# A change to a kernel

A Trainium2 kernel in Tile. Each change is traced through the code before it is run; then its result is given, and at the end why.

## The inputs

From the reference program:

~~~python
D_MODEL = 2048
BATCH = 1
SEQ = 512
DEPTH = 1
PLE_DIM = 256
HEAD_DIM = 128
ATTN_HEADS = 8
RET_HEADS = 8
ATTN_WIDTH = ATTN_HEADS * HEAD_DIM
RET_WIDTH = RET_HEADS * HEAD_DIM
MIX_WIDTH = ATTN_WIDTH + RET_WIDTH
IN_COLS = 3 * ATTN_WIDTH + 4 * RET_WIDTH
D_FF = -(-(8 * D_MODEL) // (3 * 256)) * 256
MOBA_BLOCK = 256
MOBA_TOPK = 3
MOBA_Q_CHUNK = 32
RET_CHUNK = 128
ROPE_THETA = 10000.0
RMS_EPS = 1e-6
NEG_INF = -1e30
kernel_name = "hymba_moba_retnet_hybrid_layer"
_drawn_inputs = setup_inputs
def setup_inputs(seed: int = 0) -> dict:
    key = jax.random.key(seed)
    ks = jax.random.split(key, 20)
    f32 = jnp.float32
    nrm = lambda k, shape, fan: jax.random.normal(k, shape, f32) * (fan ** -0.5)
    gain = lambda k, shape: 1.0 + 0.05 * jax.random.normal(k, shape, f32)
    return {
        "x": jax.random.normal(ks[0], (BATCH, SEQ, D_MODEL), f32),
        "p": jax.random.normal(ks[1], (DEPTH, BATCH, SEQ, PLE_DIM), f32),
        "g_mix": gain(ks[2], (DEPTH, D_MODEL)),
        "w_in": nrm(ks[3], (DEPTH, D_MODEL, IN_COLS), D_MODEL),
        "q_norm": gain(ks[4], (DEPTH, HEAD_DIM)),
        "k_norm": gain(ks[5], (DEPTH, HEAD_DIM)),
        "g_ret": gain(ks[6], (DEPTH, RET_WIDTH)),
        "w_o": nrm(ks[7], (DEPTH, MIX_WIDTH, D_MODEL), MIX_WIDTH),
        "g_ffn": gain(ks[8], (DEPTH, D_MODEL)),
        "w_gate": nrm(ks[9], (DEPTH, D_MODEL, D_FF), D_MODEL),
        "w_up": nrm(ks[10], (DEPTH, D_MODEL, D_FF), D_MODEL),
        "w_down": nrm(ks[11], (DEPTH, D_FF, D_MODEL), D_FF),
        "g_ple": gain(ks[12], (DEPTH, D_MODEL)),
        "w_ple_gate": nrm(ks[13], (DEPTH, D_MODEL, D_MODEL), D_MODEL),
        "b_ple_gate": 0.01 * jax.random.normal(ks[14], (DEPTH, D_MODEL), f32),
        "w_ple_proj": nrm(ks[15], (DEPTH, PLE_DIM, D_MODEL), PLE_DIM),
    }
def setup_inputs(seed=0):
    import zlib
    import numpy as np
    out = dict(_drawn_inputs(seed))
    spreads = {}
    factors = {'q_norm': 8.0, 'k_norm': 8.0, 'g_ret': 2.746, 'g_ple': 23.881, 'b_ple_gate': 200.0}
    for name, (base, spread) in spreads.items():
        noise = np.random.default_rng([zlib.crc32(name.encode()), seed]).standard_normal(out[name].shape)
        drawn = base * np.exp(spread * noise) if base else spread * noise
        out[name] = __import__('jax').numpy.asarray(drawn.astype(out[name].dtype))
    for name, factor in factors.items():
        out[name] = (out[name] * factor).astype(out[name].dtype)
    return out
~~~

## The kernel

This version passes the check below. Parts that the changes do not touch are left out, as marked.

~~~python
import math
from contextlib import ExitStack
import numpy as np
import concourse.bass as bass
import concourse.tile as tile
from concourse import mybir
from concourse._compat import with_exitstack
F32 = mybir.dt.float32
F32R = mybir.dt.float32r
BF16 = mybir.dt.bfloat16
AF = mybir.ActivationFunctionType
ALU = mybir.AluOpType
AX = mybir.AxisListType
P = 128
T = 512
D = 2048
NB = T // P
NC = D // P
NS = D // 512
HD = 128
NPAIR = 4
DFF = 5632
FS = DFF // 512
EPS = 1e-6
NEG = -1e30
SCALE = 1.0 / math.sqrt(HD)
@with_exitstack
def layer_kernel(ctx, tc, x, xT, pT, g_mix, wqk, w_vg, qk_norm, g_ret, w_ow, g_ffn,
                 w_gu, w_dn, g_ple, w_pl, b_pg, w_pp,
                 ident_c, rope_c, ropeT_c, decay_c, mask_c, out):
    nc = tc.nc
    PSUM = bass.MemoryType.PSUM
    def pool(name, bufs=1, side="left", **kw):
        return tc.tile_pool(name=name, bufs=bufs, side=side, reuse_waits="tile", **kw)
    consts = ctx.enter_context(tc.tile_pool(name="consts", bufs=1))
    stat = ctx.enter_context(tc.tile_pool(name="stat", bufs=4))
    rawq = ctx.enter_context(tc.tile_pool(name="rawq", bufs=4))
    wq = ctx.enter_context(tc.tile_pool(name="wq", bufs=3))
    tp_p = ctx.enter_context(tc.tile_pool(name="tp_p", bufs=2, space=PSUM))
    dram = ctx.enter_context(tc.tile_pool(name="dram", bufs=1, space=bass.MemoryType.DRAM))
    def split(H, L, src, scale=None):
        if scale is None:
            nc.scalar.activation(H, src, AF.Copy)
            nc.vector.tensor_tensor(L, src, H.bitcast(F32), op=ALU.subtract)
        else:
# ... lines 46 to 55 stand in the diff
        nc.vector.tensor_tensor(o, a, b, op=ALU.add)
    def power(dst, src, n):
        nc.gpsimd.tensor_tensor(dst, src, neghalf[:, :1].to_broadcast([P, n]), op=ALU.pow)
    def rstd_of(ssq, r):
        nc.vector.tensor_reduce(r, ssq, axis=AX.X, op=ALU.add)
        nc.vector.tensor_scalar(r, r, 1.0 / D, EPS, op0=ALU.mult, op1=ALU.add)
        power(r, r, NB)
# ... lines 63 to 69 stand in the diff
    gm = consts.tile([P, NC], F32)
    gf = consts.tile([P, NC], F32)
    gp = consts.tile([P, NC], F32)
    gr = consts.tile([P, 8], F32)
    nc.vector.memset(neghalf, -0.5)
    nc.scalar.dma_start(gm, g_mix)
    ssq = [stat.tile([P, NB, NS], F32, name=f"ssq{i}", bufs=1) for i in range(3)]
    rstd = [stat.tile([P, NB], F32, name=f"rstd{i}", bufs=1) for i in range(3)]
    ORDER = ["1", "5", "6", "3", "7", "2", "4"]
    def kept(name, n):
        return {p: dram.tile([P, n + 2 if p == "4" and n == 4 else n, 2, 256], F32R, name=f"{name}_{p}")
                for p in ORDER}
    KG = [8, 8, 6]
    s_mix = kept("mix", 8)
    s_h2 = kept("h2", 4)
    s_a = [kept(f"a{i}", n) for i, n in enumerate(KG)]
    s_h3 = kept("h3", 4)
    xd = [[dram.tile([P, NS, T], F32, name=f"x{i}_{b}") for b in range(NB)] for i in range(4)]
    ppd = [dram.tile([P, NS, T], F32, name=f"pp_{b}") for b in range(NB)]
    vd = [dram.tile([P, NB, 2, 1024], F32R, name=f"v_{i}") for i in range(2)]
    sgd = dram.tile([P, NB, 1024], F32, name="sg")
    BANK = {"1": "X", "5": "Z", "6": "Y", "3": "Z", "7": "Y", "2": "X", "4": "Y"}
# ... lines 92 to 97 left out
    pools = {}
    def later(n, fn):
        due.setdefault(now[0] + n, []).append(fn)
    def run(before=lambda i: None):
        i = -3
        while i < len(steps) or due:
            now[0] = i
            before(i)
            for n, act in ((2, "extract"), (3, "add"), (0, "multiply")):
                if 0 <= i + n < len(steps):
                    g, p, u = steps[i + n]
                    getattr(g, act)(p, u)
            for fn in due.pop(i, []):
                fn()
            i += 1
        steps.clear()
    def ev_tile(tag, bufs=2, shape=(P, T), name=None, dt=F32):
        return pools["ev"].tile(list(shape), dt, name=name or tag, tag=tag, bufs=bufs)
    def factors(a0, a1, sink):
        lo, hi = slice(0, 256), slice(256, 512)
        t = [ev_tile("t", 2, (P, 2, 256)) for _ in range(2)]
        s1, s2, s3, s4 = t[0][:, 0], t[0][:, 1], t[1][:, 0], t[1][:, 1]
        made = {"1": a0[:, lo], "5": s1, "6": s2, "3": s4, "7": s3, "2": a1[:, lo], "4": a1[:, hi]}
        first = {"5": lambda: sub(s1, a0[:, hi], a1[:, hi]), "6": lambda: sub(s2, a0[:, lo], s1),
                 "3": lambda: sub(s4, a1[:, lo], s2), "7": lambda: sub(s3, a1[:, hi], s2)}
        for p in ORDER:
            if p in first:
                first[p]()
            H, L, end = sink(p)
# ... lines 127 to 136 left out
    def factor_tile(p):
        return pools.get("s" + p, pools["s"]).tile(
            [P, 8, 2, 256], F32R, name="s" + p, tag="s" + p)
# ... lines 140 to 146 left out
    class Group:
        def __init__(self, src, units, tiles, evac, order=None, after=lambda p: None, ready=lambda p, u: None):
# ... lines 149 to 154 left out
        def load(self, q, u):
            t = rawq.tile([P, 2, T], F32, name="raw", tag={"11": "l1", "12": "bd"}.get(q, "c"))
            nc.sync.dma_start(t, self.src(int(q[0]) - 1, int(q[1]) - 1, self.units[u]))
            self.raw[q, u] = t
        def load_next(self, q, u):
            if self.next is not None:
                n, m = len(self.units), len(self.next.units)
                for v in [u] + (list(range(n, m)) if u == n - 1 else []):
                    if v < m:
                        self.next.load(q, v)
        def add(self, p, u):
            r = lambda q: self.raw[q, u]
            if p == "5":
                plus(r("11"), r("11"), r("12"))
            elif p == "6":
                plus(r("11"), r("11"), r("22"))
            elif p == "7":
                plus(r("12"), r("12"), r("22"))
                self.load("21", u)
            elif p == "4":
                plus(r("11"), r("11"), r("21"))
                self.load_next("22", u)
        def extract(self, p, u):
            wh = wq.tile([P, 2, T], F32R, name="wh", tag="wh")
            wl = wq.tile([P, 2, T], F32R, name="wl", tag="wl")
            split(wh, wl, self.raw[SOURCE[p], u])
            self.w[p, u] = wh, wl
            if p == "4":
                self.load_next("11", u)
            elif p == "7":
                self.load_next("12", u)
            self.ready(p, u)
        def multiply(self, p, u):
            wh, wl = self.w.pop((p, u))
# ... lines 189 to 195 stand in the diff
            for b in range(2):
                at = slice(b * P, (b + 1) * P)
                for c in range(2):
                    s = self.tiles[p][:, 2 * u + c]
                    mm3(self.bank[k][b], s[:, 0, at], s[:, 1, at], wh[:, c, :], wl[:, c, :],
                        first and c == 0, last and c == 1, p in "237")
            if last:
                self.after(p)
                self.evac(self, p)
    def chained(groups):
        for a, b in zip(groups, groups[1:]):
            a.next = b
        for q in ("11", "12", "22"):
            for u in range(len(groups[0].units)):
                groups[0].load(q, u)
    def evacuate(finish, ahead=None):
        def evac(g, p):
            X, Y, Z = (g.bank.get(k) for k in "XYZ")
            quarter = QUARTER.get(p)
            early = [ahead(*quarter, b) if quarter and ahead else None for b in range(2)]
            def go():
                if p == "1":
                    g.e1 = [ev_tile("e1") for _ in range(2)]
                elif p == "5":
                    g.e5 = [ev_tile("e5") for _ in range(2)]
                elif p == "6":
                    g.v = [ev_tile("v") for _ in range(2)]
                for b in range(2):
                    if p == "1":
                        nc.scalar.activation(g.e1[b], X[b], AF.Copy)
                    elif p == "5":
                        nc.scalar.activation(g.e5[b], Z[b], AF.Copy)
                    elif p == "6":
                        sub(g.v[b], Y[b], g.e1[b])
                    elif p == "3":
                        plus(g.v[b], Z[b], g.v[b])
                        finish(*quarter, b, g.v[b], early[b])
                    elif p == "7":
                        sub(g.e1[b], Y[b], g.e1[b])
                        plus(g.e5[b], g.e5[b], g.e1[b])
                        finish(*quarter, b, g.e5[b], early[b])
                    elif p == "2":
                        finish(*quarter, b, X[b], early[b])
                    elif p == "4":
                        sub(g.e1[b], Y[b], g.e1[b])
                        finish(*quarter, b, g.e1[b], early[b])
            later(1 if p == "5" else 2, go)
        return evac
# ... lines 244 to 250 stand in the diff
        a1 = ev_tile("A")
        if gain is None:
            nc.scalar.activation(a1, tps[1], AF.Copy)
            factors(tps[0], a1, sink)
        else:
            a0 = ev_tile("A")
            nc.scalar.activation(a0, tps[0], AF.Copy, scale=gain(k0))
            nc.scalar.activation(a1, tps[1], AF.Copy, scale=gain(k0 + 1))
            factors(a0, a1, sink)
    def residual(n, i, units, old, new, turn):
        outs = {}
        def ahead(th, nh, b):
            t = ev_tile("g", 4, name="xin")
            nc.sync.dma_start(t, old(2 * th + b, 2 * n + nh))
            return t
        def finish(th, nh, b, part, t):
# ... lines 267 to 269 left out
            plus(o, part, t)
# ... lines 271 to 274 left out
            sq = ev_tile("A", name="sq")
            nc.scalar.activation(sq, o, AF.Square, accum_out=ssq[j][:, tb, s:s + 1])
            outs[tb, nh] = o
            if len([k for k in outs if k[1] == nh]) < NB:
                return
            for u in range(2):
# ... lines 281 to 285 left out
                wait = 1 + 2 * u if n == 0 else units - 2 + u if nh else 1 + u
# ... lines 287 to 293 left out
    h_ctx = ctx.enter_context(ExitStack())
# ... lines 295 to 311 left out
    idle = tp_p.tile([P, T], F32, name="tp", tag="tp")
    for _ in range(10):
        nc.tensor.matmul(idle, zeros[:, :P], zeros, start=True, stop=True)
    class Plain:
# ... lines 316 to 318 left out
        def load(self, u):
            self.raw[u] = rawq.tile([P, 2, T], F32, name="raw", tag="l1" if u < 4 else "c")
            nc.sync.dma_start(self.raw[u], wqk[0, u])
        def add(self, p, u):
            pass
        def extract(self, p, u):
            self.w[u] = [wq.tile([P, 2, T], F32R, name=n, tag=n) for n in ("wh", "wl")]
            split(*self.w[u], self.raw[u])
        def multiply(self, p, u):
            if u == 0:
                self.acc = [pools["chain"].tile([P, T], F32, name=k, tag=k) for k in ("Y0", "Y1", "Z0", "Z1")]
            wh, wl = self.w.pop(u)
            for b in range(NB):
                at = slice(b * P, (b + 1) * P)
# ... lines 333 to 337 left out
        def evac(self):
            for b in range(NB):
                t = ev_tile("o", 4, name="z0")
                nc.scalar.activation(t, self.acc[b], AF.Copy)
                nc.sync.dma_start(zd[b], t)
# ... lines 343 to 347 left out
        nc.scalar.activation(t, t, AF.Copy, scale=gm[:, k:k + 1])
        return t
    def first_factors(k):
# ... lines 351 to 353 left out
        s1, s2, s3, s4 = t[0][:, 0], t[0][:, 1], t[1][:, 0], t[1][:, 1]
# ... lines 355 to 362 left out
    def values(i):
        def finish(th, nh, b, part, _):
            tb = 2 * th + b
            H = ev_tile("o", 4, name="vH", dt=F32R)
            L = ev_tile("o", 4, name="vL", dt=F32R)
# ... lines 368 to 382 left out
    nc.sync.dma_start(ident, ident_c)
    nc.sync.dma_start(gf, g_ffn)
    nc.sync.dma_start(gp, g_ple)
    nc.sync.dma_start(gr, g_ret)
    def beside(i):
        if -2 <= i < NC // 2 - 2:
            for k in (2 * i + 4, 2 * i + 5):
                t = h_chunk(k)
                split(h[:, k, 0, :], h[:, k, 1, :], t)
            first.load(i + 2)
        if 2 <= i < 2 + NC // 2:
            first_factors(i - 2)
        for at, q in ((2, "11"), (3, "12"), (6, "22")):
            if i == at:
                for u in range(4):
                    groups[0].load(q, u)
        if 7 <= i < 23:
            b, s = divmod(i - 7, NS)
            t = ev_tile("o", 4, name="xn")
            nc.sync.dma_start(t, x[b * P:(b + 1) * P, s * T:(s + 1) * T])
            sq = ev_tile("o", 4, name="sq")
            nc.scalar.activation(sq, t, AF.Square, accum_out=ssq[0][:, b, s:s + 1])
        elif i == 23:
            rstd_of(ssq[0], rstd[0])
    run(beside)
    s_ctx.close()
    ev_ctx.close()
    chain_ctx.close()
# ... lines 411 to 456 stand in the diff
    nc.sync.dma_start(tab[0], rope_c)
    nc.sync.dma_start(mask, mask_c)
    nc.sync.dma_start(gain, bass.AP(tensor=qk_norm.tensor, offset=qk_norm.offset,
                                    ap=[[0, P], [HD, 2], [1, HD]]))
    rstd1 = rstd[0]
    rstd1sq = stat.tile([P, NB], F32, name="rstd1sq", bufs=1)
    nc.vector.tensor_tensor(rstd1sq, rstd1, rstd1, op=ALU.mult)
    def load_ropeT():
        t = ap.tile([P, 2, T], F32, name="ropeT", tag="rope")
        nc.sync.dma_start(t, ropeT_c)
        bc = rp_tile("bc")
        nc.scalar.activation(bc, over_partitions(rstd1), AF.Copy)
        nc.vector.tensor_tensor(t, t, bc[:, None, :].to_broadcast([P, 2, T]), op=ALU.mult)
        tab[0] = t
    def qk_pair():
        H = ap.tile([P, T], F32R, name="qkH", tag="qkH", bufs=4)
        L = ap.tile([P, T], F32R, name="qkL", tag="qkL", bufs=4)
        return H, L
    def v_of(i):
        v = ap.tile([P, NB, 2, 256], F32R, name="v", tag="v")
        j = i % NPAIR
        for b in range(NB):
            nc.sync.dma_start(v[:, b].bitcast(F32), vd[i // NPAIR][:, b, :, j * 256:(j + 1) * 256].bitcast(F32))
        return v
    def p_tiles():
        PH = ap.tile([P, 1664], F32R, name="PH", tag="PH")
        PL = ap.tile([P, 1664], F32R, name="PL", tag="PL")
        return PH, PL
    def weighted(v, ps, j):
        PH, PL = ps
        hd = slice(j * HD, (j + 1) * HD)
        o = at_p.tile([P, T], F32, name="at", tag="at")
        for kb in range(NB):
            q0 = min(kb, 2) * P
            at = slice(384 * kb + q0, 384 * kb + T)
            mm3(o[:, q0:], v[:, kb, 0, hd], v[:, kb, 1, hd], PH[:, at], PL[:, at], kb == 0, kb == NB - 1)
        return o
    def qk_attn(i):
        made = []
        def evac(b, acc):
            z = rp_tile("z", (P, 2, 2, HD))
            a4 = acc.rearrange("p (s h d) -> p s h d", s=2, h=2)
            nc.vector.tensor_tensor(z, a4, gain[:, :, None, :].to_broadcast([P, 2, 2, HD]), op=ALU.mult)
            ms = stat.tile([P, 4], F32, name="ms")
            m = rm_tile("m", (P, 4, 2, HD // 2))
            for j in range(4):
                nc.scalar.activation(m[:, j].rearrange("p u e -> p (u e)"), acc[:, j * HD:(j + 1) * HD],
                                     AF.Square, accum_out=ms[:, j:j + 1])
            nc.vector.tensor_scalar(ms, ms, rstd1sq[:, b:b + 1], 1.0 / HD, op0=ALU.mult, op1=ALU.mult)
            nc.vector.tensor_scalar(ms, ms, EPS, None, op0=ALU.add)
            rs = stat.tile([P, 4], F32, name="rs")
            power(rs, ms, 4)
            nc.vector.tensor_scalar(rs, rs, rstd1[:, b:b + 1], None, op0=ALU.mult)
            z3 = z.rearrange("p s h d -> p (s h) d")
            zh = z.rearrange("p s h (u e) -> p (s h) u e", u=2)
            sn = tab[0][:, 1, b, :].rearrange("p (u e) -> p u e", u=2)
            for u in range(2):
                nc.gpsimd.tensor_tensor(m[:, :, u, :], zh[:, :, 1 - u, :],
                                        sn[:, u:u + 1, :].to_broadcast([P, 4, HD // 2]), op=ALU.mult)
            nc.vector.tensor_tensor(z3, z3, tab[0][:, 0, b:b + 1, :].to_broadcast([P, 4, HD]), op=ALU.mult)
            nc.vector.tensor_tensor(z3, z3, m.rearrange("p f u e -> p f (u e)"), op=ALU.add)
            nc.vector.tensor_tensor(z3, z3, rs[:, :, None].to_broadcast([P, 4, HD]), op=ALU.mult)
            made.append(z)
        if i == 0:
            for b in range(NB):
                t = rm_tile("z0")
# ... lines 523 to 567 stand in the diff
            z = rm_tile("zr")
            nc.scalar.activation(z, acc, AF.Copy)
            m = rm_tile("mr")
            half = HD // 2
            nc.scalar.dma_start(m[:half], z[half:])
            nc.scalar.dma_start(m[half:], z[:half])
            cs, sn = tab[0][:, 0, :], tab[0][:, 1, :]
            nc.vector.tensor_tensor(z, z, cs, op=ALU.mult)
            nc.vector.tensor_tensor(m, m, sn, op=ALU.mult)
            nc.vector.tensor_tensor(z, z, m, op=ALU.add)
# ... lines 578 to 656 stand in the diff
        nc.sync.dma_start(raw, pT[k * P:(k + 1) * P, :])
        both = ap.tile([P, 2, T], F32R, name="pT", tag="rope" if k == 0 else "pT")
# ... lines 659 to 667 stand in the diff
            t = rm_tile("pp")
            nc.scalar.activation(t, accs[b], AF.Copy)
# ... lines 670 to 683 stand in the diff
    groups = []
    for n in range(2):
        groups.append(Group(lambda kh, nh, u, n=n: w_ow[n, kh, nh, u], range(4), s_o,
                            residual(n, 0, 4, lambda tb, s: x[tb * P:(tb + 1) * P, s * T:(s + 1) * T],
                                     lambda tb, s: xd[0][tb][:, s], (1, gf, s_h2, s_c)),
                            None if n else in_units(((0, 1, 2), (3,))),
                            reload(s_c, s_h2, 4, turning) if n else lambda p: None))
    def swiglu(j):
        kg = min(j // 4, 2)
        act = {}
        def finish(th, nh, b, part, _):
# ... lines 695 to 699 left out
            s = ev_tile("g", 4) if th == 0 else part
            nc.scalar.activation(s, part, AF.Silu, scale=r)
            a = act[tb]
            nc.vector.scalar_tensor_tensor(a, a, r, s, op0=ALU.mult, op1=ALU.mult)
# ... lines 704 to 708 left out
    for j in range(FS):
        groups.append(Group(lambda kh, nh, u, j=j: w_gu[j, kh, nh, u], range(4), s_c, swiglu(j),
# ... lines 711 to 713 left out
    for kg in range(3):
        for n in range(2):
# ... lines 716 to 718 left out
            groups.append(Group(lambda kh, nh, u, n=n: w_dn[n, kh, nh, u], range(first[kg], first[kg + 1]), s_d[kg],
# ... lines 720 to 723 left out
    def load_bias():
        for s in range(NS):
            t = ev_tile("o", 4, name="bias")
            nc.sync.dma_start(t, bass.AP(tensor=b_pg.tensor, offset=b_pg.offset + s * T, ap=[[0, P], [1, T]]))
            bias_t.append(t)
    def gate(n):
        def ahead(th, nh, b):
            tb, s = 2 * th + b, 2 * n + nh
            t = [ev_tile("g", 4, name="xin"), ev_tile("g", 4, name="pp")]
# ... lines 733 to 735 left out
        def finish(th, nh, b, part, t):
            tb, s = 2 * th + b, 2 * n + nh
            o = ev_tile("A", name="y") if (th, nh) == (0, 0) else part
            nc.vector.scalar_tensor_tensor(o, part, rstd[2][:, tb:tb + 1], bias_t[s], op0=ALU.mult, op1=ALU.add)
            nc.scalar.activation(o, o, AF.Sigmoid)
            nc.vector.tensor_tensor(o, o, t[1], op=ALU.mult)
            plus(o, o, t[0])
            nc.sync.dma_start(out[tb * P:(tb + 1) * P, s * T:(s + 1) * T], o)
        return evacuate(finish, ahead)
    for n in range(2):
        groups.append(Group(lambda kh, nh, u, n=n: w_pl[n, kh, nh, u], range(4), s_e, gate(n),
# ... lines 747 to 753 stand in the diff
    inv_r = np.power(np.float32(10000.0), -np.linspace(0.0, 1.0, HD // 2, dtype=np.float32))
    rope = []
    for inv in (inv_a, inv_r):
        ang = (pos[:, None] * inv.astype(np.float32)[None, :]).astype(np.float64)
        c, s = np.cos(ang), np.sin(ang)
        rope.append(np.stack([np.concatenate([c, c], 1), np.concatenate([-s, s], 1)], 0))
    rel = np.arange(-P, T)[None, :] - np.arange(P)[:, None]
    g = 1.0 - 2.0 ** (-5.0 - np.arange(8))
    decay = np.where(rel[None] >= 0, g[:, None, None] ** np.maximum(rel, 0)[None], 0.0) * HD ** -0.5
    m = np.where(np.arange(P)[None, :] <= np.arange(P)[:, None], 0.0, NEG)
    f = lambda a: np.ascontiguousarray(a, dtype=np.float32)
    return {"ident_c": f(np.eye(P)),
            "rope_c": f(rope[0].reshape(2, NB, P, HD).transpose(2, 0, 1, 3)),
            "ropeT_c": f(rope[1].transpose(2, 0, 1)),
            "decay_c": f(decay), "mask_c": f(m)}
# ... lines 769 to 774 left out
def _layout(x, p, g_mix, w_in, q_norm, k_norm, g_ret, w_o, g_ffn, w_gate, w_up,
# ... lines 776 to 779 left out
    both = lambda a, b: c(np.concatenate([a.reshape(D, NPAIR, 256), b.reshape(D, NPAIR, 256)], 2)).reshape(D, -1)
# ... lines 781 to 794 left out
def kernel(**inputs):
# ... lines 796 to 799 left out
    args, feeds = {}, {}
    for name, a in arrays.items():
        feeds[f"in_{name}"] = a
        args[name] = nc.dram_tensor(f"in_{name}", a.shape, mybir.dt.from_np(a.dtype), kind="ExternalInput").ap()
# ... lines 804 to 808 left out
~~~

## The check

Each version is built for the chip and then run in the instruction-level simulator with its race detector on. The run must end, and the outputs must be finite and agree with the reference within bounds. A version can fail by a data race, a semaphore race, a deadlock, NaN or inf, wrong values, a read of memory that it has not written, or a refusal by the build. The simulator fills memory that was never written with NaN and refuses most reads of bytes that still belong to an earlier tile. Tile gives a tile its slot at its first write; tiles of one tag take their slots in the order in which the code first writes them, while other ready work may be reordered; a deadlock over slots is found when the kernel is built.

## Change 1, to the kernel above

~~~diff
--- before.py
+++ after.py
@@ -46,10 +46,19 @@
             nc.scalar.activation(H, src, AF.Copy, scale=scale)
             nc.vector.scalar_tensor_tensor(L, src, scale, H.bitcast(F32),
                                            op0=ALU.mult, op1=ALU.subtract)
+    in_order = [False]
+    def matmul(*args, **kw):
+        ins = nc.tensor.matmul(*args, **kw)
+        if in_order[0]:
+            tc.keep_in_program_order(ins)
+    def transpose(o, a):
+        ins = nc.tensor.transpose(o, a, ident)
+        if in_order[0]:
+            tc.keep_in_program_order(ins)
     def mm3(o, aH, aL, bH, bL, start, stop, goes_on=False):
-        nc.tensor.matmul(o, aH, bH, start=start, stop=False, skip_group_check=goes_on)
-        nc.tensor.matmul(o, aH, bL, start=False, stop=False, skip_group_check=goes_on)
-        nc.tensor.matmul(o, aL, bH, start=False, stop=stop, skip_group_check=goes_on)
+        matmul(o, aH, bH, start=start, stop=False, skip_group_check=goes_on)
+        matmul(o, aH, bL, start=False, stop=False, skip_group_check=goes_on)
+        matmul(o, aL, bH, start=False, stop=stop, skip_group_check=goes_on)
     def sub(o, a, b):
         nc.vector.tensor_tensor(o, a, b, op=ALU.subtract)
     def plus(o, a, b):
@@ -63,7 +72,7 @@
     def over_partitions(r):
         tp = tp_p.tile([P, T], F32, name="tp", tag="tp")
         for b in range(NB):
-            nc.tensor.transpose(tp[:, b * P:(b + 1) * P], r[:, b:b + 1].to_broadcast([P, P]), ident)
+            transpose(tp[:, b * P:(b + 1) * P], r[:, b:b + 1].to_broadcast([P, P]))
         return tp
     ident = consts.tile([P, P], F32)
     neghalf = consts.tile([P, 1], F32)
@@ -189,7 +198,7 @@
             k = BANK[p]
             first = p in OPENS and self.left[p] == len(self.units)
             if first:
-                self.bank[k] = [pools["chain"].tile([P, T], F32, name=k + str(b), tag=k + str(b))
+                self.bank[k] = [pools.get("chain" + k, pools["chain"]).tile([P, T], F32, name=k + str(b), tag=k + str(b))
                                 for b in range(2)]
             self.left[p] -= 1
             last = self.left[p] == 0
@@ -244,7 +253,7 @@
     def chunk_of(get, k):
         tp = tp_p.tile([P, T], F32, name="tp", tag="tp")
         for b in range(NB):
-            nc.tensor.transpose(tp[:, b * P:(b + 1) * P], get(b)[:, k * P:(k + 1) * P], ident)
+            transpose(tp[:, b * P:(b + 1) * P], get(b)[:, k * P:(k + 1) * P])
         return tp
     def to_factors(get, k0, sink, gain=None):
         tps = [chunk_of(get, k) for k in (k0, k0 + 1)]
@@ -411,46 +420,53 @@
     mix_ctx = ctx.enter_context(ExitStack())
     ap = mix_ctx.enter_context(pool("ap", side="right"))
     pools["ev"] = ev2 = mix_ctx.enter_context(pool("ev_mix", side="right"))
-    acc_p = mix_ctx.enter_context(pool("acc_p", 4, space=PSUM))
-    at_p = mix_ctx.enter_context(pool("at_p", 2, space=PSUM))
+    acc_ctx = ctx.enter_context(ExitStack())
+    acc_p = acc_ctx.enter_context(pool("acc_p", 4, space=PSUM))
+    at_ctx = ctx.enter_context(ExitStack())
+    at_p = at_ctx.enter_context(pool("at_p", 2, space=PSUM, side="right"))
+    in_order[0] = True
+    slot = [0]
+    pieces = {}
+    def at_slot(n, fn):
+        pieces.setdefault(slot[0] + n, []).append(fn)
+    def tick():
+        slot[0] += 1
+        for fn in pieces.pop(slot[0], []):
+            fn()
     def rp_tile(name, shape=(P, T)):
         return ev2.tile(list(shape), F32, name=name, tag="rp", bufs=4)
     def rm_tile(name, shape=(P, T), dt=F32):
         return ev2.tile(list(shape), dt, name=name, tag="rm", bufs=4)
     hT = [(h[:, k, 0, :], h[:, k, 1, :]) for k in range(NC)]
     tags = ["l1", "bd", "c"]
-    def weights(src):
-        tags.append(tags.pop(0))
-        raw = rawq.tile([P, 2, T], F32, name="raw", tag=tags[0])
-        wh = wq.tile([P, 2, T], F32R, name="wh", tag="wh")
-        wl = wq.tile([P, 2, T], F32R, name="wl", tag="wl")
-        nc.sync.dma_start(raw, src)
-        split(wh, wl, raw)
-        return wh, wl
-    def rows(units, evac):
-        accs = [acc_p.tile([P, T], F32, name="acc", tag="acc") for _ in range(NB)]
-        for u, src in enumerate(units):
-            wh, wl = weights(src)
-            for b in range(NB):
-                at = slice(b * P, (b + 1) * P)
-                for c in range(2):
-                    k = 2 * u + c
-                    H, L = hT[k]
-                    mm3(accs[b], H[:, at], L[:, at], wh[:, c, :], wl[:, c, :], k == 0, k == NC - 1)
-        for b in range(NB):
-            evac(b, accs[b])
-    def cols(units, evac):
+    stream = [wqk[i, u] for i in range(1, 2 * NPAIR) for u in range(NC // 2)] + [w_pp[n] for n in range(NS)]
+    ready = []
+    def weights():
+        while stream and len(ready) < 3:
+            tags.append(tags.pop(0))
+            raw = rawq.tile([P, 2, T], F32, name="raw", tag=tags[0])
+            wh = wq.tile([P, 2, T], F32R, name="wh", tag="wh")
+            wl = wq.tile([P, 2, T], F32R, name="wl", tag="wl")
+            nc.sync.dma_start(raw, stream.pop(0))
+            split(wh, wl, raw)
+            ready.append((wh, wl))
+        return ready.pop(0)
+    def projection(rows):
         accs = [acc_p.tile([P, T], F32, name="acc", tag="acc") for _ in range(4)]
-        for u, src in enumerate(units):
-            wh, wl = weights(src)
+        for u in range(NC // 2):
+            wh, wl = weights()
             for f in range(4):
+                if f % 2 == 0:
+                    tick()
                 at = slice(f * P, (f + 1) * P)
                 for c in range(2):
                     k = 2 * u + c
                     H, L = hT[k]
-                    mm3(accs[f], wh[:, c, at], wl[:, c, at], H, L, k == 0, k == NC - 1)
-        for f in range(4):
-            evac(f, accs[f])
+                    if rows:
+                        mm3(accs[f], H[:, at], L[:, at], wh[:, c, :], wl[:, c, :], k == 0, k == NC - 1)
+                    else:
+                        mm3(accs[f], wh[:, c, at], wl[:, c, at], H, L, k == 0, k == NC - 1)
+        return accs
     tab = [ap.tile([P, 2, NB, HD], F32, name="rope", tag="rope")]
     sides = ap.tile([P, 3, P], F32, name="sides", tag="dec")
     mask, gain = sides[:, 0, :], sides[:, 1:, :]
@@ -523,45 +539,56 @@
                 nc.sync.dma_start(t, zd[b])
                 evac(b, t)
         else:
-            rows([wqk[i, u] for u in range(NC // 2)], evac)
+            for b, acc in enumerate(projection(True)):
+                evac(b, acc)
         return made
     def attend(z, v, j):
-        got = []
-        for s in range(2):
-            tp = tp_p.tile([P, T], F32, name="tp", tag="tp")
-            for b in range(NB):
-                nc.tensor.transpose(tp[:, b * P:(b + 1) * P], z[b][:, s, j, :], ident)
-            H, L = qk_pair()
-            split(H, L, tp)
-            got += [H, L]
-        qH, qL, kH, kL = got
-        PH, PL = p_tiles()
-        nc.vector.tensor_scalar(PH[:, 1408:1536], ident, 0.0, None, op0=ALU.mult)
-        nc.vector.tensor_scalar(PL[:, 1408:1536], ident, 0.0, None, op0=ALU.mult)
-        for qb in range(NB):
-            nk = (qb + 1) * P
-            q = slice(qb * P, nk)
-            n = max(nk, 256)
-            s = at_p.tile([P, T], F32, name="at", tag="at")
-            mm3(s[:, :n], qH[:, q], qL[:, q], kH[:, :n], kL[:, :n], True, True)
-            nc.vector.tensor_tensor(s[:, q], s[:, q], mask, op=ALU.add)
-            mx = stat.tile([P, 1], F32, name="mx")
-            nc.vector.tensor_reduce(mx, s[:, :nk], axis=AX.X, op=ALU.max, negate=True)
-            nc.vector.tensor_scalar(mx, mx, SCALE, None, op0=ALU.mult)
-            pt = ap.tile([P, T], F32, name="pt", tag="pt", bufs=2)
-            sm = stat.tile([P, 1], F32, name="sm")
-            nc.scalar.activation(pt[:, :nk], s[:, :nk], AF.Exp, bias=mx, scale=SCALE, accum_out=sm)
-            nc.vector.reciprocal(sm, sm)
-            nc.vector.tensor_scalar(pt[:, :nk], pt[:, :nk], sm, None, op0=ALU.mult)
-            tp = tp_p.tile([P, T], F32, name="tp", tag="tp")
-            for kb in range(qb + 1):
-                nc.tensor.transpose(tp[:, kb * P:(kb + 1) * P], pt[:, kb * P:(kb + 1) * P], ident)
-            blocks = lambda t: t.rearrange("p (k c) -> p k c", c=P)[:, qb:4 * qb + 1:3, :]
-            split(blocks(PH), blocks(PL), tp[:, :nk].rearrange("p (k c) -> p k c", c=P))
-        o = weighted(v, (PH, PL), j)
-        a = ev_tile("A", name="o")
-        nc.scalar.activation(a, o, AF.Copy)
-        return a
+        got, pts, ps = [], {}, []
+        def turned():
+            for s in range(2):
+                tp = tp_p.tile([P, T], F32, name="tp", tag="tp")
+                for b in range(NB):
+                    transpose(tp[:, b * P:(b + 1) * P], z[b][:, s, j, :])
+                H, L = qk_pair()
+                split(H, L, tp)
+                got.extend([H, L])
+        def scores(qbs):
+            qH, qL, kH, kL = got
+            for qb in qbs:
+                nk = (qb + 1) * P
+                q = slice(qb * P, nk)
+                n = max(nk, 256)
+                s = at_p.tile([P, T], F32, name="at", tag="at")
+                mm3(s[:, :n], qH[:, q], qL[:, q], kH[:, :n], kL[:, :n], True, True)
+                nc.vector.tensor_tensor(s[:, q], s[:, q], mask, op=ALU.add)
+                mx = stat.tile([P, 1], F32, name="mx")
+                nc.vector.tensor_reduce(mx, s[:, :nk], axis=AX.X, op=ALU.max, negate=True)
+                nc.vector.tensor_scalar(mx, mx, SCALE, None, op0=ALU.mult)
+                pt = ap.tile([P, T], F32, name="pt", tag="pt", bufs=2)
+                sm = stat.tile([P, 1], F32, name="sm")
+                nc.scalar.activation(pt[:, :nk], s[:, :nk], AF.Exp, bias=mx, scale=SCALE, accum_out=sm)
+                nc.vector.reciprocal(sm, sm)
+                nc.vector.tensor_scalar(pt[:, :nk], pt[:, :nk], sm, None, op0=ALU.mult)
+                pts[qb] = pt
+        def weights_turned(qbs):
+            if not ps:
+                ps.extend(p_tiles())
+                for t in ps:
+                    nc.vector.tensor_scalar(t[:, 1408:1536], ident, 0.0, None, op0=ALU.mult)
+            PH, PL = ps
+            for qb in qbs:
+                nk = (qb + 1) * P
+                tp = tp_p.tile([P, T], F32, name="tp", tag="tp")
+                for kb in range(qb + 1):
+                    transpose(tp[:, kb * P:(kb + 1) * P], pts[qb][:, kb * P:(kb + 1) * P])
+                blocks = lambda t: t.rearrange("p (k c) -> p k c", c=P)[:, qb:4 * qb + 1:3, :]
+                split(blocks(PH), blocks(PL), tp[:, :nk].rearrange("p (k c) -> p k c", c=P))
+        def result():
+            o = weighted(v, ps, j)
+            a = ev_tile("A", name="o")
+            nc.scalar.activation(a, o, AF.Copy)
+            return a
+        return turned, scores, weights_turned, result
     def qk_ret(i):
         made = []
         def evac(f, acc):
@@ -578,79 +605,98 @@
             H, L = qk_pair()
             split(H, L, z)
             made.append((H, L))
-        cols([wqk[i, u] for u in range(NC // 2)], evac)
+        for f, acc in enumerate(projection(False)):
+            evac(f, acc)
         return made
     def retain(qk, v, j, h):
         (qH, qL), (kH, kL) = qk[j], qk[2 + j]
-        dec = ap.tile([P, P + T], F32, name="dec", tag="dec")
-        nc.sync.dma_start(dec, decay_c[h])
-        sg = rp_tile("sg", (P, NB, HD))
-        nc.sync.dma_start(sg, sgd[:, :, h * HD:(h + 1) * HD])
-        PH, PL = p_tiles()
-        for kb in range(NB):
-            q0 = min(kb, 2) * P
-            n = T - q0
-            d0 = P - (kb * P - q0)
-            s = at_p.tile([P, T], F32, name="at", tag="at")
-            k = slice(kb * P, (kb + 1) * P)
-            mm3(s[:, :n], kH[:, k], kL[:, k], qH[:, q0:], qL[:, q0:], True, True)
-            pf = ap.tile([P, T], F32, name="pt", tag="pt", bufs=2)
-            nc.vector.tensor_tensor(pf[:, :n], s[:, :n], dec[:, d0:d0 + n], op=ALU.mult)
-            at = slice(384 * kb + q0, 384 * kb + T)
-            split(PH[:, at], PL[:, at], pf[:, :n])
-        hd = slice(j * HD, (j + 1) * HD)
-        r = rp_tile("r", (P, NB, HD))
-        ms = stat.tile([P, NB], F32, name="ms")
-        for half in range(2):
-            o = at_p.tile([P, 2, 2, HD], F32, name="at", tag="at")
-            for qb in (2 * half, 2 * half + 1):
-                for kb in range(qb + 1):
-                    at = slice(384 * kb + qb * P, 384 * kb + (qb + 1) * P)
-                    nc.tensor.matmul(o[:, qb % 2], PH[:, at], v[:, kb, :, hd], start=kb == 0, stop=False)
-                    nc.tensor.matmul(o[:, qb % 2], PL[:, at], v[:, kb, :, hd], start=False, stop=kb == qb)
-            both = slice(2 * half, 2 * half + 2)
-            nc.scalar.activation(r[:, both], o[:, :, 0], AF.Copy)
-            plus(r[:, both], r[:, both], o[:, :, 1])
-        sq = ap.tile([P, T], F32, name="pt", tag="pt", bufs=2)
-        for qb in range(NB):
-            nc.scalar.activation(sq[:, qb * P:(qb + 1) * P], r[:, qb], AF.Square, accum_out=ms[:, qb:qb + 1])
-        nc.vector.tensor_scalar(ms, ms, 1.0 / HD, EPS, op0=ALU.mult, op1=ALU.add)
-        rs = stat.tile([P, NB], F32, name="rs")
-        power(rs, ms, NB)
-        for qb in range(NB):
-            nc.vector.scalar_tensor_tensor(r[:, qb], r[:, qb], rs[:, qb:qb + 1], sg[:, qb],
-                                           op0=ALU.mult, op1=ALU.mult)
-        tp = tp_p.tile([P, T], F32, name="tp", tag="tp")
-        for qb in range(NB):
-            nc.tensor.transpose(tp[:, qb * P:(qb + 1) * P], r[:, qb], ident)
-        a = ev_tile("A", name="r")
-        nc.scalar.activation(a, tp, AF.Copy, scale=gr[:, h:h + 1])
-        return a
+        own = {}
+        def load():
+            own["dec"] = ap.tile([P, P + T], F32, name="dec", tag="dec")
+            nc.sync.dma_start(own["dec"], decay_c[h])
+            own["sg"] = rp_tile("sg", (P, NB, HD))
+            nc.sync.dma_start(own["sg"], sgd[:, :, h * HD:(h + 1) * HD])
+        def scores(kbs):
+            if 0 in kbs:
+                own["p"] = p_tiles()
+            PH, PL = own["p"]
+            for kb in kbs:
+                q0 = min(kb, 2) * P
+                n = T - q0
+                d0 = P - (kb * P - q0)
+                s = at_p.tile([P, T], F32, name="at", tag="at")
+                k = slice(kb * P, (kb + 1) * P)
+                mm3(s[:, :n], kH[:, k], kL[:, k], qH[:, q0:], qL[:, q0:], True, True)
+                pf = ap.tile([P, T], F32, name="pt", tag="pt", bufs=2)
+                nc.vector.tensor_tensor(pf[:, :n], s[:, :n], own["dec"][:, d0:d0 + n], op=ALU.mult)
+                at = slice(384 * kb + q0, 384 * kb + T)
+                split(PH[:, at], PL[:, at], pf[:, :n])
+        def normed():
+            hd = slice(j * HD, (j + 1) * HD)
+            PH, PL = own["p"]
+            r = own["r"] = rp_tile("r", (P, NB, HD))
+            ms = stat.tile([P, NB], F32, name="ms")
+            for half in range(2):
+                o = at_p.tile([P, 2, 2, HD], F32, name="at", tag="at")
+                for qb in (2 * half, 2 * half + 1):
+                    for kb in range(qb + 1):
+                        at = slice(384 * kb + qb * P, 384 * kb + (qb + 1) * P)
+                        matmul(o[:, qb % 2], PH[:, at], v[:, kb, :, hd], start=kb == 0, stop=False)
+                        matmul(o[:, qb % 2], PL[:, at], v[:, kb, :, hd], start=False, stop=kb == qb)
+                both = slice(2 * half, 2 * half + 2)
+                nc.scalar.activation(r[:, both], o[:, :, 0], AF.Copy)
+                plus(r[:, both], r[:, both], o[:, :, 1])
+            sq = ap.tile([P, T], F32, name="pt", tag="pt", bufs=2)
+            for qb in range(NB):
+                nc.scalar.activation(sq[:, qb * P:(qb + 1) * P], r[:, qb], AF.Square, accum_out=ms[:, qb:qb + 1])
+            nc.vector.tensor_scalar(ms, ms, 1.0 / HD, EPS, op0=ALU.mult, op1=ALU.add)
+            rs = stat.tile([P, NB], F32, name="rs")
+            power(rs, ms, NB)
+            for qb in range(NB):
+                nc.vector.scalar_tensor_tensor(r[:, qb], r[:, qb], rs[:, qb:qb + 1], own["sg"][:, qb],
+                                               op0=ALU.mult, op1=ALU.mult)
+        def result():
+            tp = tp_p.tile([P, T], F32, name="tp", tag="tp")
+            for qb in range(NB):
+                transpose(tp[:, qb * P:(qb + 1) * P], own["r"][:, qb])
+            a = ev_tile("A", name="r")
+            nc.scalar.activation(a, tp, AF.Copy, scale=gr[:, h:h + 1])
+            return a
+        return load, scores, normed, result
     def back(p, pairs):
         nc.scalar.dma_start(s_o[p][:, pairs].bitcast(F32), s_mix[p][:, pairs].bitcast(F32))
-    qk, v = qk_attn(0), v_of(0)
     s_o = {}
     def mixed(i, made):
         spilled = spill(s_mix, i, 0)
         direct = into(s_o, i)
         factors(*made, lambda p: (direct if p in s_o else spilled)(p))
+    def heads(i, made, v):
+        out = []
+        if i < NPAIR:
+            (turn0, scores0, weights0, result0), (turn1, scores1, weights1, result1) = \
+                [attend(made, v, j) for j in range(2)]
+            plan = ((7, turn0), (8, lambda: scores0((0, 1))), (10, lambda: weights0((0, 1))),
+                    (10, lambda: scores0((2, 3))), (11, turn1), (12, lambda: weights0((2, 3))),
+                    (12, lambda: scores1((0, 1))), (14, lambda: out.append(result0())),
+                    (14, lambda: weights1((0, 1))), (14, lambda: scores1((2, 3))),
+                    (16, lambda: weights1((2, 3))), (18, lambda: out.append(result1())))
+        else:
+            (load0, scores0, normed0, result0), (load1, scores1, normed1, result1) = \
+                [retain(made, v, j, 2 * (i - NPAIR) + j) for j in range(2)]
+            plan = ((1, load0), (5, lambda: scores0((0, 1))), (6, lambda: scores0((2, 3))), (6, load1),
+                    (8, normed0), (9, lambda: scores1((0, 1))), (10, lambda: scores1((2, 3))),
+                    (11, lambda: out.append(result0())), (12, normed1), (15, lambda: out.append(result1())))
+        for n, fn in plan:
+            at_slot(n, fn)
+        at_slot(plan[-1][0], lambda: mixed(i, out))
     for i in range(2 * NPAIR):
-        if i < NPAIR:
-            made = [attend(qk, v, j) for j in range(2)]
-        else:
-            made = [retain(qk, v, j, 2 * (i - NPAIR) + j) for j in range(2)]
-        if i + 2 != 2 * NPAIR:
-            mixed(i, made)
-        if i + 1 < 2 * NPAIR:
-            if i + 1 == NPAIR:
-                load_ropeT()
-            qk = qk_attn(i + 1) if i + 1 < NPAIR else qk_ret(i + 1)
-            v = v_of(i + 1)
-        if i + 2 == 2 * NPAIR:
-            h_ctx.close()
-            pools["s"] = ctx.enter_context(pool("s2"))
-            s_o.update({p: factor_tile(p) for p in "1563"})
-            mixed(i, made)
+        if i == NPAIR:
+            load_ropeT()
+        qk = qk_attn(i) if i < NPAIR else qk_ret(i)
+        heads(i, qk, v_of(i))
+    h_ctx.close()
+    pools["s"] = ctx.enter_context(pool("s2"))
+    s_o.update({p: factor_tile(p) for p in "1563"})
     pTH = []
     for k in range(2):
         raw = rm_tile("praw")
@@ -659,9 +705,11 @@
         pTH.append([both[:, 0], both[:, 1]])
         split(*pTH[k], raw)
     for n in range(NS):
-        wh, wl = weights(w_pp[n])
+        wh, wl = weights()
         accs = [acc_p.tile([P, T], F32, name="acc", tag="acc") for _ in range(NB)]
         for b in range(NB):
+            if b % 2 == 0:
+                tick()
             at = slice(b * P, (b + 1) * P)
             for c in range(2):
                 mm3(accs[b], pTH[c][0][:, at], pTH[c][1][:, at], wh[:, c, :], wl[:, c, :], c == 0, c == 1)
@@ -670,14 +718,24 @@
             nc.sync.dma_start(ppd[b][:, n], t)
         for p in "156" if n < 3 else "3":
             back(p, slice(2 * n, 2 * n + 2) if n < 3 else slice(0, 6))
-    mix_ctx.close()
-    later_s = ctx.enter_context(pool("s3"))
-    pools.update({"s" + p: later_s for p in "724"})
-    pools["ev"] = ctx.enter_context(pool("ev3", side="right"))
+    acc_ctx.close()
     pools["chain"] = ctx.enter_context(pool("chain2", space=PSUM))
-    s_o.update({p: factor_tile(p) for p in "724"})
-    for p in "724":
-        nc.sync.dma_start(s_o[p].bitcast(F32), s_mix[p].bitcast(F32))
+    def take_over(i):
+        if 0 <= i < 10:
+            tick()
+        if i == 5:
+            at_ctx.close()
+            pools["chainY"] = ctx.enter_context(pool("chain3", space=PSUM, side="right"))
+        if i == 8:
+            assert not pieces
+            in_order[0] = False
+            mix_ctx.close()
+            later_s = ctx.enter_context(pool("s3"))
+            pools.update({"s" + p: later_s for p in "724"})
+            pools["ev"] = ctx.enter_context(pool("ev3", side="right"))
+            s_o.update({p: factor_tile(p) for p in "724"})
+            for p in "724":
+                nc.sync.dma_start(s_o[p].bitcast(F32), s_mix[p].bitcast(F32))
     s_c, s_e = {}, {}
     s_d = [{}, {}, {}]
     turning = {"1": 4, "5": 1}
@@ -747,7 +805,11 @@
                             None if n else in_units(((0, 1), (3,), (2,)))))
     chained(groups)
     b_at = steps.index((groups[-2], "3", 0))
-    run(lambda i: load_bias() if i == b_at else None)
+    def before(i):
+        take_over(i)
+        if i == b_at:
+            load_bias()
+    run(before)
 def _constants():
     pos = np.arange(T, dtype=np.float32)
     inv_a = np.power(np.float32(10000.0), -np.arange(0, HD, 2, dtype=np.float32) / np.float32(HD))
~~~

### Trace

1. Hunks in order.
 - `matmul`/`transpose` wrappers add `tc.keep_in_program_order` while `in_order[0]`; `mm3`, `over_partitions` and `chunk_of` go through them.
 - Group banks come from `pools.get("chain"+k, pools["chain"])`.
 - `acc_p` and `at_p` get their own stacks, `at_p` on the right side of PSUM.
 - `slot`, `pieces`, `at_slot` and `tick` are new. `weights()` becomes a stream three units deep.
 - `projection` replaces `rows` and `cols` and ticks twice per unit.
 - `attend` and `retain` are cut into pieces, which touch tags `qkH`, `qkL`, `PH`, `PL`, `pt`, `at`, `tp`, `dec`, `rp`, `A`, `v`.
 - `heads` schedules the pieces and `mixed`. The loop over i is rewritten; `h_ctx.close()` and the first `s_o.update` move after it.
 - The `w_pp` loop ticks. `take_over` finishes the pieces inside `run`, closes `at_ctx` at 5 and `mix_ctx` at 8, and loads "724".

2. Slot numbers. `projection` has `for u in range(NC // 2)` with a tick at f=0 and f=2, so 16 ticks. i=0 uses `zd` and has none. After projection i the slot is 16i: 0, 16, ..., 96 for i=6, 112 for i=7. The `w_pp` loop adds 2 for each of 4 n, reaching 120. `take_over` ticks at i=0..9, reaching 121..130.

3. Weight stream. 7*8 units plus 4 `w_pp` gives 60 entries; calls are 7*8+4=60. A call starts with at most two ready pairs and makes the third, and the pair popped earlier has had its matmuls written already. `wq` has bufs=3, so the new pair waits for that earlier pair's matmuls only. At the end `stream` is empty and `ready.pop(0)` still holds pairs. The counts agree.

4. Attention pieces, base b. `scores0((0,1))` at b+8 fills both `pt` slots; `weights0((0,1))` at b+10 reads them before `scores0((2,3))` at b+10, as the plan lists it. The same pairing holds at b+12, b+14 and b+16. `PH`/`PL` of head 0 are last read by `result0` at b+14, before `weights1((0,1))` takes the single slot. The zeroed columns 1408:1536 are the block kb=3, qb=2, which `weighted` reads for kb=3; `weights_turned` writes the zeros on its first call. The `qkH` and `qkL` tags hold 4, all last read by b+14. Nothing is missing here.

5. Is `v`, with one slot, overwritten? `v_of(i)` is called at slot 16i, while `result1` of i-1 runs at 16(i-1)+18 = 16i+2. The tiles are distinct, so the DMA into the new tile waits for release of the old one. Its first readers are at 16i+14 (16i+8 for retention), written after `result1`. No wait leads back, provided the blocked DMA lets other ready DMAs pass, as the task's account of Tile allows.

6. `load_ropeT` at i=4, slot 48: do its tiles form a cycle? Four `z` of i=3 fill tag `rp` until `turn1` at 48-0+11=59. `bc` needs a fifth, and its writer copies a `tp` bank, so one of two `tp` banks stays held. `turn0` at 55 writes `tp` twice and `turn1` twice; a bank freed by each `split` serves the next. With slots taken as they come free, `turn1` completes, `z` is released and `bc` proceeds. The projection matmuls before slot 59 read only `h` and the weights, so the kept order on TensorE closes no loop. With strict rotation of `tp` it would hang; the printed code does not decide that, so it remains a modest possibility.

7. Retention pieces. `dec` of head 0 is last read at base+6 by `scores0((2,3))`, ahead of `load1` in the plan. The `mask` in the `dec` slot is last read at slot 62 and `load0` of i=4 is at 65. `rp` holds sg0, sg1, r0, r1: four. `qk_ret(i)` writes its four pairs at 16i; the previous block's last score is at 16i-6 for retention, and at 62 against 64 for attention.

8. The last block, i=7, base 112: `scores1` at 121 and 122, `result0` at 123, `normed1` at 124, `result1` and `mixed` at 127, which is `take_over` i=6. `at_ctx.close()` at i=5 (slot 126) follows the last `at` tile. `assert not pieces` at i=8 holds. PSUM: tp 2 + chain2 X and Z 4 + at or Y 2 = 8 banks. Whether "6" opens Y only at i=6 depends on `in_units`, whose lines are left out; `((0, 1, 2), (3,))` suggests three units each of "1" and "5" first.

9. Who fills each chunk of the first-output factors? `mixed(i)` turns two [P,T] tiles into chunk i, through `into(s_o, i)` or `spill(s_mix, i, 0)`, chosen by `p in s_o` when the piece runs. Before the change, i=6 called `mixed` after `s_o.update({... for p in "1563"})`, so chunks 6 and 7 went direct.
 Now `heads(6)` has base 96 and `plan[-1][0]` is 15, so `mixed(6)` runs at slot 111. Projection 7 ticks 97..112, so this is u=7, f=0, while `s_o` is still `{}`. Every factor of chunk 6 takes `spilled` into `s_mix`.

10. Does anything bring chunk 6 back? `back(p, slice(2 * n, 2 * n + 2) if n < 3 else slice(0, 6))`: n=0 copies 0:2, n=1 2:4, n=2 4:6 for "156"; n=3 copies 0:6 for "3". No call covers index 6. `mixed(7)` at slot 127 finds "1563" in `s_o` and writes chunk 7 only. The whole-tile DMA from `s_mix` is for "724" alone. Group 0 has no `after`, and group 1's `reload` names `s_c`.
 So `s_o["1"][:, 6]`, and the same index of "5", "6" and "3", is never written.

11. Is it read? `multiply` takes `self.tiles[p][:, 2 * u + c]`; for u=3, c=0 this is index 6, in both `w_ow` groups. The bytes lie in the new `s2` pool, taken after `h_ctx.close()`, so they are unwritten in this tile and probably hold what an earlier tile left. The matmul reads them on every schedule. No tile is missing at allocation and the shapes are legal, so the build has no evident ground to refuse.

12. Weighing. The certain fault is the unwritten chunk 6 of four factor tiles, met in the first group's unit 3. The slot cycle around `bc` and `tp` would be met earlier, but only under a rotation that the described free pool does not use. If the read were let through, NaN or wrong values would follow it. The forecast is a refused read of memory that this tile never had written.

Verdict before the run: it reads memory that it has not written, or goes out of bounds (chance of passing: 4 in 100).

### Result

The version read memory that it had not written, or went out of bounds.

~~~text
RuntimeError: Attempt to read data for sbuf tensor s1_6360 (id: 1013) accessed memory that's potentially conflicting with
  - h_154 (line 305, id: 18)
~~~

## Trying a fix

Steps 9 to 11 found this. The message's `s1_6360` (id 1013) is the factor tile `s_o["1"]`; its never-written chunk 6 lies on bytes of `h_154` (line 305, id 18). `back` must also fetch index 6 for "1", "5", "6" and "3".

~~~diff
--- before.py
+++ after.py
@@ -718,5 +718,5 @@
             nc.sync.dma_start(ppd[b][:, n], t)
         for p in "156" if n < 3 else "3":
-            back(p, slice(2 * n, 2 * n + 2) if n < 3 else slice(0, 6))
+            back(p, slice(2 * n, (2, 4, 7)[n]) if n < 3 else slice(0, 7))
     acc_ctx.close()
     pools["chain"] = ctx.enter_context(pool("chain2", space=PSUM))
~~~

`mixed(6)` spills chunk 6 at slot 111, before any `back` call, so the copies 4:7 and 0:7 fill it; `mixed(7)` still writes chunk 7 directly. No tile or byte of space is added. The build already placed every slot. What remains is a fault hidden behind the first read, in the handover of the `ap` and PSUM pools or in the left-out lines of `spill`; that seems modest. Chance of passing: 88 in 100.

The patched version passed the check.

The pass confirms that no other fault stopped the build or the simulator; the patched version was not run on a chip. It cures the fault: chunk 6 now comes back for all four tiles, and no schedule line changes. For "156" one copy now takes three chunks, so chunks 4 and 5 share their DMA with chunk 6. Both `w_ow` groups read the same tiles, so no second place needs mending.

## Why change 1 failed

An index of a factor tile has to be filled either by a direct write or by a copy back before `multiply` reads it. Before the change the call for i=6 came after `s_o.update({p: factor_tile(p) for p in "1563"})`, so chunks 6 and 7 went direct and copying 0:6 was enough.

The rule comes from the stated check: most reads of bytes that still belong to an earlier tile are refused, the matmul's here among them. By the code a chip would be harmed too, since the matmuls would take leftover bytes as factors; not run.

The trace in hindsight. Steps 9 and 10 decided it, and step 11 named the reader and the pool opened after `h` was closed; all three hold.

The patched version keeps the same `bc`, `tp` and `v` code, so step 6's possible hang did not come about, and nothing went against step 5's proviso, in the build or the simulator. Step 8 rested on the left-out `in_units` for when "6" opens Y; the pass raises nothing against it, for the build and the simulator only.

To carry over. When a change moves a write that picks its destination while the kernel is traced, such as by `p in s_o`, recompute at which slot it runs against the line that fills the table, then check that the copy ranges plus the direct writes cover every index that `multiply` reads.
